# A change to a kernel

A Trainium2 kernel in Tile for eight cores. Each change is traced through the code before it is run; then its result is given, and at the end why.

## The inputs

From the reference program:

~~~python
D_MODEL = 2048
BATCH = 1
SEQ = 1024
DEPTH = 1
PLE_DIM = 256
ATTN_WIDTH = D_MODEL // 2
POOL_WIDTH = D_MODEL - ATTN_WIDTH
HEAD_DIM = 64
N_HEADS = ATTN_WIDTH // HEAD_DIM
N_KV_HEADS = max(1, N_HEADS // 8)
KV_GROUP = N_HEADS // N_KV_HEADS
WINDOW = 128
BLOCK = WINDOW
POOL_WINDOWS = (2, 4, 8, 16)
N_POOL_GROUPS = len(POOL_WINDOWS)
POOL_GROUP_DIM = POOL_WIDTH // N_POOL_GROUPS
REL_BUCKETS = 32
REL_MAX_DIST = 128
LN_EPS = 1e-5
DEEPNORM_ALPHA = (2.0 * DEPTH) ** 0.25
DEEPNORM_BETA = (8.0 * DEPTH) ** -0.25
Q_COLS = N_HEADS * HEAD_DIM
KV_COLS = N_KV_HEADS * HEAD_DIM
SPLIT_SIZES = (Q_COLS, KV_COLS, KV_COLS, ATTN_WIDTH, POOL_WIDTH, POOL_WIDTH)
SPLIT_POINTS = tuple(int(c) for c in np.cumsum(SPLIT_SIZES)[:-1])
IN_COLS = int(sum(SPLIT_SIZES))
kernel_name = "hymba_swa_sink_pool_deepnorm"
_drawn_inputs = setup_float32
def setup_float32(seed: int = 0) -> dict:
    key = jax.random.key(0)
    ks = jax.random.split(key, 14)
    f32 = jnp.float32
    x = jax.random.normal(ks[0], (BATCH, SEQ, D_MODEL), f32)
    p = jax.random.normal(ks[1], (DEPTH, BATCH, SEQ, PLE_DIM), f32)
    w_in = jax.random.normal(ks[2], (DEPTH, D_MODEL, IN_COLS), f32) * D_MODEL ** -0.5
    b_in = jax.random.normal(ks[3], (DEPTH, IN_COLS), f32) * 0.02
    w_out = jax.random.normal(ks[4], (DEPTH, D_MODEL, D_MODEL), f32) * (D_MODEL ** -0.5 * DEEPNORM_BETA)
    attn_sinks = jax.random.normal(ks[5], (DEPTH, N_HEADS), f32) * 0.5
    rel_bias = jax.random.normal(ks[6], (REL_BUCKETS, N_HEADS), f32) * 0.1
    w_pool = jax.random.normal(ks[7], (DEPTH, N_POOL_GROUPS, POOL_GROUP_DIM, POOL_GROUP_DIM), f32) * POOL_GROUP_DIM ** -0.5
    pool_scale = 1.0 + 0.1 * jax.random.normal(ks[8], (DEPTH, POOL_WIDTH), f32)
    w_ple = jax.random.normal(ks[9], (DEPTH, PLE_DIM, D_MODEL), f32) * PLE_DIM ** -0.5
    w_gate_ple = jax.random.normal(ks[10], (DEPTH, D_MODEL, D_MODEL), f32) * D_MODEL ** -0.5
    ln_gain = 1.0 + 0.02 * jax.random.normal(ks[11], (DEPTH, D_MODEL), f32)
    ln_bias = 0.02 * jax.random.normal(ks[12], (DEPTH, D_MODEL), f32)
    return {"x": x, "p": p, "w_in": w_in, "b_in": b_in, "w_out": w_out,
            "attn_sinks": attn_sinks, "rel_bias": rel_bias, "w_pool": w_pool,
            "pool_scale": pool_scale, "w_ple": w_ple, "w_gate_ple": w_gate_ple,
            "ln_gain": ln_gain, "ln_bias": ln_bias}
def setup_float32(seed=0):
    import zlib
    import numpy as np
    out = dict(_drawn_inputs(seed))
    spreads = {}
    factors = {'b_in': 8.0,
     'attn_sinks': 61.315,
     'rel_bias': 26.333,
     'pool_scale': 3.58,
     'ln_gain': 8.44,
     'ln_bias': 8.442}
    for name, (base, spread) in spreads.items():
        noise = np.random.default_rng([zlib.crc32(name.encode()), seed]).standard_normal(out[name].shape)
        drawn = base * np.exp(spread * noise) if base else spread * noise
        out[name] = __import__('jax').numpy.asarray(drawn.astype(out[name].dtype))
    for name, factor in factors.items():
        out[name] = (out[name] * factor).astype(out[name].dtype)
    return out
def setup_inputs():
    return {k: jnp.asarray(v).astype(jnp.bfloat16) for k, v in setup_float32(0).items()}
~~~

## The kernel

This version passes the check below.

~~~python
import numpy as np
import ml_dtypes
import concourse.bass as bass
import concourse.mybir as mybir
from concourse.libnrt import (
    PhysicalAddress,
    get_dma_mask_from_physical,
    logical_to_physical_core_id,
)
from concourse.kernels.custom_comms.operand import DstId, remote_transfer
BF = mybir.dt.bfloat16
F32 = mybir.dt.float32
ACT = mybir.ActivationFunctionType
ALU = mybir.AluOpType
AX = mybir.AxisListType
ALPHA = float(2.0**0.25)
NEG = -1e30
COL4 = ("core_b", "hbm")
OQ, OKV, OG, OU, OP = 0, 1024, 1280, 2304, 3328
C_ID, C_J, C_A, C_A0, C_AP, C_AH, C_PEN, C_W = 0, 128, 256, 384, 512, 528, 544, 545
def input_shard_spec():
    return {
        "x": (None, "core_a", None),
        "p": (None, None, "core_a", None),
        "w_out": (None, None, COL4),
        "w_gate_ple": (None, None, COL4),
        "w_ple": (None, None, COL4),
        "ln_gain": (None, COL4),
        "ln_bias": (None, COL4),
        "attn_sinks": (None, COL4),
        "rel_bias": (None, COL4),
        "w_pool": (None, COL4, None, None),
        "pool_scale": (None, COL4),
    }
def _constants():
    tab = np.zeros((8, 128, C_W), np.float32)
    t = np.arange(128)
    for pid in range(8):
        r, c = divmod(pid, 4)
        w = 2 ** (c + 1)
        lag = t[None, :] - t[:, None]
        inside = (lag >= 0) & (lag < w)
        eye = np.eye(128)
        main = inside / w - eye
        first = inside / np.minimum(t + 1, w)[None, :] - eye
        lagp = lag + 128
        prev = ((lagp >= 0) & (lagp < w)) / w
        tab[pid, :, C_ID : C_ID + 128] = eye
        tab[pid, :, C_J : C_J + 128] = eye[::-1]
        tab[pid, :, C_A : C_A + 128] = main
        tab[pid, :, C_A0 : C_A0 + 128] = first if r == 0 else main
        tab[pid, :, C_AP : C_AP + 16] = prev[:, :16]
        tab[pid, :, C_AH : C_AH + 16] = prev[:, :16] * (r == 1)
        tab[pid, :, C_PEN] = NEG if r == 0 else 0.0
    return tab.astype(ml_dtypes.bfloat16)
def _onehot():
    j = np.arange(384)
    d = 255 - j
    ok = (d >= 0) & (d < 128)
    df = np.maximum(d, 1).astype(np.float32)
    large = 16 + (np.log(df / np.float32(16)) / np.float32(np.log(8.0)) * np.float32(16)).astype(np.int32)
    b = np.where(d < 16, np.maximum(d, 0), np.minimum(large, 31))
    oh = np.zeros((33, 384), np.float32)
    oh[np.where(ok, b, 32), j] = 1.0
    return oh.astype(ml_dtypes.bfloat16)
def _routes(arm, targets):
    src = int(arm) % 128
    first = arm.logical - arm.logical % 8
    free, per, res = 0xFFFF, 16 // len(targets), []
    for t in targets:
        phys = logical_to_physical_core_id(first + t, arm.node_id_4, trn_type="TRN2")
        ok = get_dma_mask_from_physical(src, phys) & free
        mask = sum(1 << e for e in [e for e in range(16) if ok >> e & 1][:per])
        free &= ~mask
        pa = PhysicalAddress.from_phys(phys)
        res.append((t, DstId(rid=pa.rid, pnc=pa.pnc), mask))
    return res
def kernel(tc, ins, outs):
    nc = tc.nc
    out = outs[0]
    PE, V, S, G, SP = nc.tensor, nc.vector, nc.scalar, nc.gpsimd, nc.sync
    pid = nc.partition_id()
    c4 = pid % 4
    r2 = pid // 4
    hk = c4 // 2
    sp_pid = SP.partition_id()
    x, p, w_in, b_in = ins["x"], ins["p"], ins["w_in"], ins["b_in"]
    cst_d = nc.inline_tensor(_constants(), name="core_tables")
    id_d = nc.inline_tensor(np.eye(128).astype(ml_dtypes.bfloat16), name="identity")
    oh_d = nc.inline_tensor(_onehot(), name="bucket_onehot")
    l_d = nc.dram_tensor("hankel_lines", [4, 384], BF)
    with (
        tc.sbuf_pool(name="sb", bufs=1) as sb,
        tc.sbuf_pool(name="wk", bufs=2) as wk,
        tc.psum_pool(name="ps", bufs=1) as ps,
    ):
        def acc(name="acc"):
            return ps.tile([128, 512], F32, name=name, tag="acc", bufs=4)
        def tp(name="tp"):
            return ps.tile([128, 1024], BF, name=name, tag="tp", bufs=2)
        kv_all = sb.tile([128, 9, 256], BF, name="kv_all")
        uh_all = sb.tile([128, 8, 256], BF, name="uh_all")
        bT = sb.tile([128, 8, 512], BF, name="bT")
        aT = [sb.tile([128, 8, 256], BF, name=f"aT{h}") for h in range(2)]
        st_all = [sb.tile([128, 8, 12 if i == 3 else 6], F32, name=f"st_all{i}") for i in range(4)]
        obuf = [sb.tile([128, 2, 4, 512], BF, name=f"obuf{i}") for i in range(4)]
        shared = [kv_all[:, 1:9, :], uh_all[96:128], bT[:]] + [t[:] for t in aT + st_all + obuf]
        with (
            tc.collective(replica_groups=[list(range(8))], shared_outs=shared, sems=24) as cc,
            tc.manual_schedule(),
        ):
            s_kv, s_uh, s_b, s_a0, s_a1 = cc.sems[:5]
            s_a = [s_a0, s_a1]
            s_st = cc.sems[5:9]
            s_o = [cc.sems[9:14], cc.sems[14:19]]
            s_l = cc.sems[19:24]
            ident_t = sb.tile([128, 128], BF, name="ident")
            ident = ident_t[:]
            S.dma_start(out=ident, in_=id_d[:, :])
            wz = sb.tile([128, 512], BF, name="wz", tag="t1")
            V.memset(wz[:], 0.0)
            warm = acc("warm")
            for _ in range(5):
                PE.matmul(warm[:], lhsT=wz[:, 0:128], rhs=wz[:], start=True, stop=True)
            xn = sb.tile([128, 4, 2048], BF, name="xn", tag="big")
            wkv = sb.tile([128, 16, 256], BF, name="wkv", tag="w1")
            wu = sb.tile([128, 16, 256], BF, name="wu", tag="w2")
            wgp = sb.tile([128, 16, 256], BF, name="wgp")
            wq = sb.tile([128, 16, 256], BF, name="wq")
            wg = sb.tile([128, 16, 256], BF, name="wg")
            xv = x[0].rearrange("(i p) d -> p i d", p=128)
            wv = w_in[0].rearrange("(k p) n -> p k n", p=128)
            def ld_w(eng, t, col, k0, k1):
                eng.dma_start(out=t[:, k0:k1, :], in_=wv[:, k0:k1, col])
            def ld_x(a0, a1):
                SP.dma_start(out=xn[:, :, a0:a1], in_=xv[:, :, a0:a1])
            ucol = bass.ds(c4 * 256 + OU, 256)
            ld_x(0, 256)
            ld_x(256, 512)
            ld_w(SP, wu, ucol, 0, 4)
            ld_x(512, 1024)
            ld_w(SP, wu, ucol, 4, 8)
            ld_x(1024, 1536)
            ld_w(SP, wu, ucol, 8, 12)
            ld_x(1536, 2048)
            ld_w(SP, wkv, bass.ds(OKV, 256), 0, 8)
            ld_w(SP, wkv, bass.ds(OKV, 256), 8, 16)
            ld_w(SP, wu, ucol, 12, 16)
            cst = sb.tile([128, C_W], BF, name="cst")
            SP.dma_start(out=cst[:], in_=cst_d[bass.ds(pid, 1)].rearrange("o p f -> (o p) f"))
            cols = sb.tile([128, 8], BF, name="cols")
            for n, off in ((0, OQ), (2, OG), (4, OP)):
                SP.dma_start(
                    out=cols[:, n : n + 2],
                    in_=b_in[0, bass.ds(c4 * 256 + off, 256)].rearrange("(j p) -> p j", p=128),
                )
            SP.dma_start(out=cols[:, 6:8], in_=ins["pool_scale"][0].rearrange("(j p) -> p j", p=128))
            sink = sb.tile([128, 4], BF, name="sink")
            SP.dma_start(out=sink[:], in_=ins["attn_sinks"][0:1, :].broadcast_to([128, 4]))
            for k in (0, 8):
                ld_w(SP, wq, bass.ds(c4 * 256 + OQ, 256), k, k + 8)
            oh = sb.tile([33, 384], BF, name="oh")
            G.dma_start(out=oh[:], in_=oh_d[:, :])
            relb = sb.tile([33, 4], BF, name="relb")
            V.memset(relb[32:33, :], NEG)
            G.dma_start(out=relb[0:32, :], in_=ins["rel_bias"][:, :])
            kvb = sb.tile([128, 256], BF, name="kvb")
            G.dma_start(out=kvb[:], in_=b_in[0:1, OKV : OKV + 256].broadcast_to([128, 256]))
            V.memset(kv_all[:, 0, :], 0.0)
            mhalf = sb.tile([128, 1], F32, name="mhalf")
            V.memset(mhalf[:], -0.5)
            xT = sb.tile([128, 16, 512], BF, name="xT")
            xTo = sb.tile([128, 16, 128], BF, name="xTo", tag="t4")
            up = [acc("up0"), acc("up1")]
            def xpose(g):
                t = tp("xtp")
                for kk in range(2):
                    kd = 2 * g + kk
                    for i in range(4):
                        o = kk * 512 + i * 128
                        PE.transpose(t[:, o : o + 128], xn[:, i, kd * 128 : (kd + 1) * 128], ident)
                dst = xT[:, 2 * g : 2 * g + 2, :]
                src = t[:].rearrange("p (k t) -> p k t", k=2)
                if g % 2 == 0:
                    V.tensor_copy(out=dst, in_=src)
                else:
                    S.copy(out=dst, in_=src)
                G.tensor_copy(out=xTo[:, 2 * g : 2 * g + 2, :], in_=xT[:, 2 * g : 2 * g + 2, bass.ds(c4 * 128, 128)])
            def umm(g):
                for k in (2 * g, 2 * g + 1):
                    for i in range(4):
                        PE.matmul(
                            up[i // 2][:, (i % 2) * 256 : (i % 2) * 256 + 256],
                            lhsT=xT[:, k, i * 128 : (i + 1) * 128],
                            rhs=wu[:, k, :],
                            start=k == 0 and i % 2 == 0,
                            stop=k == 15,
                            skip_group_check=True,
                        )
            for g in range(8):
                xpose(g)
                if g > 0:
                    umm(g - 1)
                if g == 5:
                    lp = acc("lp")
                    PE.matmul(lp[0:4, 0:384], lhsT=relb[:], rhs=oh[:], start=True, stop=True)
                    ls = sb.tile([4, 384], BF, name="ls")
                    V.tensor_copy(out=ls[:], in_=lp[0:4, 0:384])
                    SP.dma_start(out=l_d[:, :], in_=ls[:])
                    hank = sb.tile([128, 4, 256], BF, name="hank", tag="t2")
                    l_ap = l_d[:, :]
                    SP.dma_start(
                        out=hank[:],
                        in_=bass.AP(tensor=l_ap.tensor, offset=l_ap.offset, ap=[[1, 128], [384, 4], [1, 256]]),
                    )
            kvp = acc("kvp")
            for k in range(16):
                PE.matmul(kvp[:, 0:256], lhsT=xTo[:, k, :], rhs=wkv[:, k, :], start=k == 0, stop=k == 15)
            kvo = sb.tile([128, 256], BF, name="kvo")
            V.tensor_add(out=kvo[:], in0=kvp[:, 0:256], in1=kvb[:])
            inc = cc.remote_dma_broadcast_einops(
                kv_all[:, 1:9, :], kvo[:], remote_sem=s_kv, repeat="R p f -> S p R f"
            )
            cc.wait_inc(s_kv, inc, acquire=[kv_all[:, 1:9, :]])
            umm(7)
            u = sb.tile([128, 4, 256], BF, name="u")
            for h2 in (1, 0):
                S.copy(out=u[:, 2 * h2 : 2 * h2 + 2, :], in_=up[h2][:].rearrange("p (i n) -> p i n", i=2))
            inc = cc.remote_dma_broadcast_einops(
                uh_all[96:128], u[96:128, 3, :], remote_sem=s_uh, repeat="R p f -> S p R f"
            )
            cc.wait_inc(s_uh, inc, acquire=[uh_all[96:128]])
            gain = sb.tile([128, 512], BF, name="gain")
            G.dma_start(out=gain[:], in_=ins["ln_gain"][0:1, :].broadcast_to([128, 512]))
            lnb = sb.tile([128, 512], BF, name="lnb", tag="t1")
            G.dma_start(out=lnb[:], in_=ins["ln_bias"][0:1, :].broadcast_to([128, 512]))
            for k in (0, 8):
                ld_w(SP, wg, bass.ds(c4 * 256 + OG, 256), k, k + 8)
            wpool = sb.tile([128, 2, 256], BF, name="wpool")
            SP.dma_start(out=wpool[:], in_=ins["w_pool"][0, 0].rearrange("(k p) n -> p k n", p=128))
            for k in (0, 8):
                ld_w(SP, wgp, bass.ds(c4 * 256 + OP, 256), k, k + 8)
            wgate = sb.tile([128, 16, 512], BF, name="wgate", tag="big")
            woutb = sb.tile([128, 8, 512], BF, name="woutb", tag="w1")
            wouta = sb.tile([128, 8, 512], BF, name="wouta", tag="w2")
            wple = sb.tile([128, 2, 512], BF, name="wple")
            xr = sb.tile([128, 4, 512], BF, name="xr", tag="t4")
            wgv = ins["w_gate_ple"][0].rearrange("(k p) n -> p k n", p=128)
            wov = ins["w_out"][0].rearrange("(k p) n -> p k n", p=128)
            SP.dma_start(out=wple[:], in_=ins["w_ple"][0].rearrange("(k p) n -> p k n", p=128))
            pn = sb.tile([128, 4, 256], BF, name="pn", tag="t2")
            SP.dma_start(out=pn[:], in_=p[0, 0].rearrange("(i p) d -> p i d", p=128))
            SP.dma_start(out=xr[:], in_=xv[:, :, bass.ds(c4 * 512, 512)])
            for k in (0, 8):
                SP.dma_start(out=wgate[:, k : k + 8, :], in_=wgv[:, k : k + 8, :])
            SP.dma_start(out=woutb[:], in_=wov[:, 8:16, :])
            SP.dma_start(out=wouta[:], in_=wov[:, 0:8, :])
            colf = sb.tile([128, 8], F32, name="colf")
            V.tensor_copy(out=colf[:], in_=cols[:])
            hcol = sb.tile([128, 8], F32, name="hcol")
            V.tensor_scalar_mul(out=hcol[:], in0=cols[:], scalar1=0.5)
            sinkf = sb.tile([128, 4], F32, name="sinkf")
            V.tensor_copy(out=sinkf[:], in_=sink[:])
            def proj(w, j, name):
                a = acc(name)
                for k in range(16):
                    PE.matmul(a[:], lhsT=w[:, k, j * 128 : (j + 1) * 128], rhs=xT[:, k, :], start=k == 0, stop=k == 15)
                return a
            def silu_a(a, n):
                th = wk.tile([128, 512], BF, name="th")
                S.activation(out=th[:], in_=a[:], func=ACT.Tanh, bias=hcol[:, n : n + 1], scale=0.5)
                hb = wk.tile([128, 512], F32, name="hb", tag="f512", bufs=3)
                S.activation(out=hb[:], in_=a[:], func=ACT.Identity, bias=hcol[:, n : n + 1], scale=0.5)
                return th, hb
            def silu_b(th, hb, dst):
                V.scalar_tensor_tensor(out=dst, in0=th[:], scalar=1.0, in1=hb[:], op0=ALU.add, op1=ALU.mult)
            qT = sb.tile([128, 2, 512], BF, name="qT")
            def qproj(j):
                a = proj(wq, j, "q")
                V.tensor_scalar(
                    out=qT[:, j, :], in0=a[:], scalar1=colf[:, j : j + 1], scalar2=0.125, op0=ALU.add, op1=ALU.mult
                )
            ksel = sb.tile([128, 5, 2, 64], BF, name="ksel")
            vsel = sb.tile([128, 5, 64], BF, name="vsel")
            for d in range(2):
                V.tensor_copy(out=ksel[:, :, d, :], in_=kv_all[:, bass.ds(r2 * 4, 5), bass.ds(hk * 64, 64)])
            V.tensor_copy(out=vsel[:], in_=kv_all[:, bass.ds(r2 * 4, 5), bass.ds(hk * 64 + 128, 64)])
            qproj(0)
            kT = sb.tile([128, 640], BF, name="kT")
            t = tp("ktp")
            for j in range(5):
                PE.transpose(t[:, j * 128 : (j + 1) * 128], ksel[:, j].rearrange("p a d -> p (a d)"), ident)
            V.tensor_copy(out=kT[:], in_=t[:, 0:640])
            bias = sb.tile([128, 4, 256], BF, name="bias")
            bias0 = sb.tile([128, 4, 256], BF, name="bias0")
            for h2 in range(2):
                bp = acc("bp")
                PE.matmul(
                    bp[:], lhsT=cst[:, C_J : C_J + 128], rhs=hank[:, 2 * h2 : 2 * h2 + 2, :], start=True, stop=True
                )
                V.tensor_copy(out=bias[:, 2 * h2 : 2 * h2 + 2, :], in_=bp[:].rearrange("p (h k) -> p h k", h=2))
            V.tensor_copy(out=bias0[:, :, 128:256], in_=bias[:, :, 128:256])
            V.tensor_scalar(
                out=bias0[:, :, 0:128], in0=bias[:, :, 0:128], scalar1=cst[:, C_PEN : C_PEN + 1], scalar2=None, op0=ALU.add
            )
            uh = sb.tile([128, 256], BF, name="uh")
            V.memset(uh[:], 0.0)
            V.tensor_copy(out=uh[96:128, :], in_=uh_all[96:128, bass.ds(c4, 1), :].rearrange("p o f -> p (o f)"))
            qproj(1)
            sg = sb.tile([128, 2, 512], BF, name="sg")
            sgp = sb.tile([128, 2, 512], BF, name="sgp")
            ao = [sb.tile([128, 2, 256], BF, name=f"ao{h}") for h in range(2)]
            prs = {}
            pTs = {}
            def scores(i):
                bb = bias0 if i == 0 else bias
                sc = [ps.tile([128, 2, 256], F32, name="sc", tag="sc", bufs=2) for _ in range(2)]
                for h in range(4):
                    lo = (h % 2) * 64
                    PE.matmul(
                        sc[h % 2][:, h // 2, :],
                        lhsT=qT[lo : lo + 64, h // 2, i * 128 : (i + 1) * 128],
                        rhs=kT[lo : lo + 64, i * 128 : i * 128 + 256],
                        start=True,
                        stop=True,
                    )
                ss = wk.tile([128, 4, 256], F32, name="ss")
                mx = wk.tile([128, 4], F32, name="mx")
                for h in range(4):
                    V.tensor_tensor_reduce(
                        out=ss[:, h, :],
                        in0=sc[h % 2][:, h // 2, :],
                        in1=bb[:, h, :],
                        scale=1.0,
                        scalar=sinkf[:, h : h + 1],
                        op0=ALU.add,
                        op1=ALU.max,
                        accum_out=mx[:, h : h + 1],
                    )
                prs[i] = ss, mx
            def softmax(i):
                ss, mx = prs[i]
                nm = wk.tile([128, 4], F32, name="nm")
                V.tensor_scalar_mul(out=nm[:], in0=mx[:], scalar1=-1.0)
                es = wk.tile([128, 4], F32, name="es")
                V.tensor_sub(out=es[:], in0=sinkf[:], in1=mx[:])
                den = wk.tile([128, 4], F32, name="den")
                pr = wk.tile([128, 4, 256], BF, name="pr")
                for h in range(4):
                    S.activation(
                        out=pr[:, h, :], in_=ss[:, h, :], func=ACT.Exp, bias=nm[:, h : h + 1], accum_out=den[:, h : h + 1]
                    )
                S.activation(out=es[:], in_=es[:], func=ACT.Exp)
                prs[i] = (pr, den, es)
            def normal(i):
                pr, den, es = prs[i]
                V.tensor_add(out=den[:], in0=den[:], in1=es[:])
                rd = wk.tile([128, 4], F32, name="rd")
                V.reciprocal(out=rd[:], in_=den[:])
                for h in range(4):
                    V.tensor_scalar(
                        out=pr[:, h, :], in0=pr[:, h, :], scalar1=rd[:, h : h + 1], scalar2=None, op0=ALU.mult
                    )
            def step(i, w, j, n, dst, before=()):
                a = proj(w, j, "g")
                for f in before:
                    f()
                scores(i)
                t = silu_a(a, n)
                softmax(i)
                silu_b(*t, dst)
                normal(i)
            def transp(i):
                pr = prs[i][0]
                t = tp("ptp")
                for h in range(4):
                    for kk in range(2):
                        o = (h * 2 + kk) * 128
                        PE.transpose(t[:, o : o + 128], pr[:, h, kk * 128 : (kk + 1) * 128], ident)
                pT = wk.tile([128, 4, 2, 128], BF, name="pT")
                S.copy(out=pT[:], in_=t[:].rearrange("p (h k q) -> p h k q", h=4, k=2))
                pTs[i] = pT
            def pv(i):
                pT = pTs[i]
                av = acc("av")
                for h in range(4):
                    lo = (h % 2) * 64
                    for kk in range(2):
                        PE.matmul(
                            av[lo : lo + 64, (h // 2) * 128 : (h // 2) * 128 + 128],
                            lhsT=vsel[:, i + kk, :],
                            rhs=pT[:, h, kk, :],
                            start=kk == 0,
                            stop=kk == 1,
                        )
                V.tensor_tensor(
                    out=ao[i // 2][:, :, (i % 2) * 128 : (i % 2) * 128 + 128],
                    in0=av[:, 0:256].rearrange("p (j q) -> p j q", j=2),
                    in1=sg[:, :, i * 128 : (i + 1) * 128],
                    op=ALU.mult,
                )
            def gather(src, dst, sem):
                for arm in tc.SwitchCoreId([mybir.EngineType.Pool], n=256):
                    rk = arm.logical % 8
                    c = rk % 4
                    cc.remote_dma_fused(
                        [
                            remote_transfer(
                                dst_ids=[d],
                                dma_engine_mask=m,
                                remote_sem=sem.sem,
                                src=src[:],
                                dst=dst[:, 2 * c : 2 * c + 2, :],
                            )
                            for _, d, m in _routes(arm, range(rk - c, rk - c + 4))
                        ]
                    )
                cc.wait_inc(sem, 16, acquire=[dst[:]])
            res = sb.tile([128, 4, 512], F32, name="res")
            def gate(i):
                ts = slice(i * 128, (i + 1) * 128)
                gp_ = acc("gate")
                for k in range(16):
                    PE.matmul(gp_[:], lhsT=xT[:, k, ts], rhs=wgate[:, k, :], start=k == 0, stop=k == 15)
                pp = acc("ple")
                for k in range(2):
                    PE.matmul(pp[:], lhsT=pT2[:, k, ts], rhs=wple[:, k, :], start=k == 0, stop=k == 1)
                th = wk.tile([128, 512], F32, name="gth", tag="f512", bufs=3)
                S.activation(out=th[:], in_=gp_[:], func=ACT.Tanh, scale=0.5)
                V.scalar_tensor_tensor(out=th[:], in0=th[:], scalar=1.0, in1=pp[:], op0=ALU.add, op1=ALU.mult)
                V.scalar_tensor_tensor(out=res[:, i, :], in0=xr[:, i, :], scalar=ALPHA, in1=th[:], op0=ALU.mult, op1=ALU.add)
            step(0, wg, 0, 2, sg[:, 0, :])
            step(1, wg, 1, 3, sg[:, 1, :])
            pT2 = sb.tile([128, 2, 512], BF, name="pT2")
            t = tp("petp")
            for k in range(2):
                for i in range(4):
                    o = (k * 4 + i) * 128
                    PE.transpose(t[:, o : o + 128], pn[:, i, k * 128 : (k + 1) * 128], ident)
            S.mul(out=pT2[:], in_=t[:].rearrange("p (k t) -> p k t", k=2), mul=0.5)
            step(2, wgp, 0, 4, sgp[:, 0, :], [lambda: transp(0)])
            step(3, wgp, 1, 5, sgp[:, 1, :], [lambda: pv(0), lambda: transp(1)])
            diff = sb.tile([128, 2, 512], BF, name="diff")
            for ch in range(2):
                dp = acc("dp")
                cs = slice(ch * 128, ch * 128 + 128)
                for i in range(4):
                    o = i * 128
                    am = C_A0 if i == 0 else C_A
                    PE.matmul(dp[:, o : o + 128], lhsT=u[:, i, cs], rhs=cst[:, am : am + 128], start=True, stop=False)
                    ex = uh[:, cs] if i == 0 else u[:, i - 1, cs]
                    ea = C_AH if i == 0 else C_AP
                    PE.matmul(dp[:, o : o + 16], lhsT=ex, rhs=cst[:, ea : ea + 16], start=False, stop=True)
                V.tensor_copy(out=diff[:, ch, :], in_=dp[:])
            gate(0)
            pv(1)
            gather(ao[0], aT[0], s_a[0])
            transp(2)
            bo = sb.tile([128, 2, 512], BF, name="bo")
            for j in range(2):
                mp = acc("mp")
                for ch in range(2):
                    PE.matmul(
                        mp[:], lhsT=wpool[:, ch, j * 128 : (j + 1) * 128], rhs=diff[:, ch, :], start=ch == 0, stop=ch == 1
                    )
                V.scalar_tensor_tensor(
                    out=bo[:, j, :], in0=mp[:], scalar=colf[:, 6 + j : 7 + j], in1=sgp[:, j, :], op0=ALU.mult, op1=ALU.mult
                )
            gather(bo, bT, s_b)
            gate(1)
            pv(2)
            transp(3)
            gate(2)
            pv(3)
            gather(ao[1], aT[1], s_a[1])
            ys = {}
            def outproj(i):
                halves = 2 if i == 3 else 1
                w = 512 // halves
                y = wk.tile([128, 512], F32, name="y")
                st = wk.tile([128, halves * 6], F32, name=f"st{halves}")
                for h in range(halves):
                    c = slice(h * w, h * w + w)
                    op_ = acc("op")
                    for k in range(8):
                        PE.matmul(
                            op_[:, 0:w], lhsT=bT[:, k, i * 128 : (i + 1) * 128], rhs=woutb[:, k, c], start=k == 0, stop=False
                        )
                    for k in range(8):
                        PE.matmul(
                            op_[:, 0:w],
                            lhsT=aT[i // 2][:, k, (i % 2) * 128 : (i % 2) * 128 + 128],
                            rhs=wouta[:, k, c],
                            start=False,
                            stop=k == 7,
                        )
                    V.tensor_add(out=y[:, c], in0=op_[:, 0:w], in1=res[:, i, c])
                    V.bn_stats(out=st[:, h * 6 : h * 6 + 6], in_=y[:, c])
                inc = cc.remote_dma_broadcast_einops(
                    st_all[i][:], st[:], remote_sem=s_st[i], repeat="R p f -> S p R f"
                )
                cc.wait_inc(s_st[i], inc, acquire=[st_all[i][:]])
                ys[i] = y
            zs = {}
            def norm_a(i):
                y = ys[i]
                n = 12 if i == 3 else 6
                sts = wk.tile([128, 4, n], F32, name=f"sts{n}")
                V.tensor_copy(out=sts[:], in_=st_all[i][:, bass.ds(r2 * 4, 4), :])
                mv = wk.tile([128, 2], F32, name="mv")
                V.bn_aggr(out=mv[:], in_=sts[:].rearrange("p c s -> p (c s)"))
                ve = wk.tile([128, 1], F32, name="ve")
                V.tensor_scalar_add(out=ve[:], in0=mv[:, 1:2], scalar1=1e-5)
                rs = wk.tile([128, 1], F32, name="rs")
                G.tensor_tensor(out=rs[:], in0=ve[:], in1=mhalf[:], op=ALU.pow)
                z = wk.tile([128, 512], F32, name="z", tag="f512", bufs=3)
                for c in parts(i):
                    V.scalar_tensor_tensor(
                        out=z[:, c], in0=y[:, c], scalar=mv[:, 0:1], in1=gain[:, c], op0=ALU.subtract, op1=ALU.mult
                    )
                zs[i] = (z, rs)
            def parts(i):
                return [slice(0, 256), slice(256, 512)] if i == 3 else [slice(0, 512)]
            def norm_b(i):
                z, rs = zs[i]
                for n, c in enumerate(parts(i)):
                    o = obuf[i][:, 0, 0, c]
                    V.scalar_tensor_tensor(out=o, in0=z[:, c], scalar=rs[:], in1=lnb[:, c], op0=ALU.mult, op1=ALU.add)
                    for arm in tc.SwitchCoreId([mybir.EngineType.Pool], n=256):
                        rk = arm.logical % 8
                        if rk == 0:
                            cc.wait_inc(s_o[0][i + n], 3 * 16, acquire=[obuf[i][:, 0, 1:4, c]])
                            cc.wait_inc(s_o[1][i + n], 4 * 8, acquire=[obuf[i][:, 1, :, c]])
                            continue
                        ((_, d, m),) = _routes(arm, [0])
                        cc.remote_dma_fused(
                            [
                                remote_transfer(
                                    dst_ids=[d],
                                    dma_engine_mask=m,
                                    remote_sem=s_o[rk // 4][i + n].sem,
                                    src=o,
                                    dst=obuf[i][:, rk // 4, rk % 4, c],
                                )
                            ],
                            local_sem=s_l[i + n],
                        )
                        cc.wait_inc(s_l[i + n], bin(m).count("1"), acquire_for_writing=[o])
            ov = out[0].rearrange("(r i p) d -> i r p d", r=2, p=128)
            def store(i, r, eng, rank):
                with tc.If(rank == 0):
                    for c in parts(i):
                        eng.dma_start(
                            out=ov[i, r].rearrange("p (c d) -> p c d", c=4)[:, :, c], in_=obuf[i][:, r, :, c]
                        )
            def norm(i):
                norm_a(i)
                norm_b(i)
            outproj(0)
            norm(0)
            store(0, 0, SP, sp_pid)
            store(0, 1, SP, sp_pid)
            outproj(1)
            outproj(2)
            norm(1)
            store(1, 0, SP, sp_pid)
            store(1, 1, SP, sp_pid)
            norm(2)
            gate(3)
            outproj(3)
            store(2, 0, SP, sp_pid)
            store(2, 1, SP, sp_pid)
            norm(3)
            store(3, 0, SP, sp_pid)
            store(3, 1, S, pid)
~~~

## The check

Each version is built for the chip and then run in the instruction-level simulator with its race detector on. The run must end, and the outputs must be finite and agree with the reference within bounds. A version can fail by a data race, a semaphore race, a deadlock, NaN or inf, wrong values, a read of memory that it has not written, or a refusal by the build. The simulator fills memory that was never written with NaN and refuses most reads of bytes that still belong to an earlier tile. Tile gives a tile its slot at its first write; tiles of one tag take their slots in the order in which the code first writes them, while other ready work may be reordered; a deadlock over slots is found when the kernel is built.

## Change 1, to the kernel above

~~~diff
--- before.py
+++ after.py
@@ -63,10 +63,10 @@
     oh = np.zeros((33, 384), np.float32)
     oh[np.where(ok, b, 32), j] = 1.0
     return oh.astype(ml_dtypes.bfloat16)
-def _routes(arm, targets):
+def _routes(arm, targets, most=16):
     src = int(arm) % 128
     first = arm.logical - arm.logical % 8
-    free, per, res = 0xFFFF, 16 // len(targets), []
+    free, per, res = 0xFFFF, min(most, 16 // len(targets)), []
     for t in targets:
         phys = logical_to_physical_core_id(first + t, arm.node_id_4, trn_type="TRN2")
         ok = get_dma_mask_from_physical(src, phys) & free
@@ -104,7 +104,9 @@
         aT = [sb.tile([128, 8, 256], BF, name=f"aT{h}") for h in range(2)]
         st_all = [sb.tile([128, 8, 12 if i == 3 else 6], F32, name=f"st_all{i}") for i in range(4)]
         obuf = [sb.tile([128, 2, 4, 512], BF, name=f"obuf{i}") for i in range(4)]
-        shared = [kv_all[:, 1:9, :], uh_all[96:128], bT[:]] + [t[:] for t in aT + st_all + obuf]
+        spare = sb.tile([128, 2, 2], BF, name="spare")
+        V.memset(spare[:], 0.0)
+        shared = [spare[:, 1, :], kv_all[:, 1:9, :], uh_all[96:128], bT[:]] + [t[:] for t in aT + st_all + obuf]
         with (
             tc.collective(replica_groups=[list(range(8))], shared_outs=shared, sems=24) as cc,
             tc.manual_schedule(),
@@ -474,6 +476,7 @@
             pv(3)
             gather(ao[1], aT[1], s_a[1])
             ys = {}
+            stats_done = {}
             def outproj(i):
                 halves = 2 if i == 3 else 1
                 w = 512 // halves
@@ -495,7 +498,7 @@
                             stop=k == 7,
                         )
                     V.tensor_add(out=y[:, c], in0=op_[:, 0:w], in1=res[:, i, c])
-                    V.bn_stats(out=st[:, h * 6 : h * 6 + 6], in_=y[:, c])
+                    stats_done[i] = V.bn_stats(out=st[:, h * 6 : h * 6 + 6], in_=y[:, c])
                 inc = cc.remote_dma_broadcast_einops(
                     st_all[i][:], st[:], remote_sem=s_st[i], repeat="R p f -> S p R f"
                 )
@@ -523,36 +526,42 @@
                 return [slice(0, 256), slice(256, 512)] if i == 3 else [slice(0, 512)]
             def norm_b(i):
                 z, rs = zs[i]
-                for n, c in enumerate(parts(i)):
-                    o = obuf[i][:, 0, 0, c]
+                srcs = [obuf[i][:, 0, 0, c] for c in parts(i)]
+                for c, o in zip(parts(i), srcs):
                     V.scalar_tensor_tensor(out=o, in0=z[:, c], scalar=rs[:], in1=lnb[:, c], op0=ALU.mult, op1=ALU.add)
-                    for arm in tc.SwitchCoreId([mybir.EngineType.Pool], n=256):
-                        rk = arm.logical % 8
-                        if rk == 0:
-                            cc.wait_inc(s_o[0][i + n], 3 * 16, acquire=[obuf[i][:, 0, 1:4, c]])
-                            cc.wait_inc(s_o[1][i + n], 4 * 8, acquire=[obuf[i][:, 1, :, c]])
-                            continue
-                        ((_, d, m),) = _routes(arm, [0])
+                for arm in tc.SwitchCoreId([mybir.EngineType.Pool], n=256):
+                    rk = arm.logical % 8
+                    ((_, d, m),) = _routes(arm, [0], 8)
+                    for n, (c, o) in enumerate(zip(parts(i), srcs)):
                         cc.remote_dma_fused(
                             [
                                 remote_transfer(
                                     dst_ids=[d],
                                     dma_engine_mask=m,
                                     remote_sem=s_o[rk // 4][i + n].sem,
-                                    src=o,
-                                    dst=obuf[i][:, rk // 4, rk % 4, c],
+                                    src=o if rk else spare[:, 0, :],
+                                    dst=obuf[i][:, rk // 4, rk % 4, c] if rk else spare[:, 1, :],
                                 )
                             ],
                             local_sem=s_l[i + n],
                         )
-                        cc.wait_inc(s_l[i + n], bin(m).count("1"), acquire_for_writing=[o])
+                        if rk == 0:
+                            cc.wait_inc(s_o[0][i + n], 4 * 8, acquire=[obuf[i][:, 0, 1:4, c]])
+                            cc.wait_inc(s_o[1][i + n], 4 * 8, acquire=[obuf[i][:, 1, :, c]])
             ov = out[0].rearrange("(r i p) d -> i r p d", r=2, p=128)
-            def store(i, r, eng, rank):
+            def store(i, r, eng, rank, after=None):
                 with tc.If(rank == 0):
                     for c in parts(i):
-                        eng.dma_start(
+                        ins_ = eng.dma_start(
                             out=ov[i, r].rearrange("p (c d) -> p c d", c=4)[:, :, c], in_=obuf[i][:, r, :, c]
                         )
+                        if after is not None:
+                            tc.add_manual_dep(
+                                ins_.ins,
+                                after.ins.name,
+                                mybir.DependencyInfo(mybir.DependencyClass.Sync, mybir.DependencyReason.DATA),
+                                reason="the last statistics go first",
+                            )
             def norm(i):
                 norm_a(i)
                 norm_b(i)
@@ -561,15 +570,17 @@
             store(0, 0, SP, sp_pid)
             store(0, 1, SP, sp_pid)
             outproj(1)
-            outproj(2)
             norm(1)
             store(1, 0, SP, sp_pid)
             store(1, 1, SP, sp_pid)
+            outproj(2)
             norm(2)
             gate(3)
             outproj(3)
-            store(2, 0, SP, sp_pid)
-            store(2, 1, SP, sp_pid)
+            store(2, 0, SP, sp_pid, stats_done[3])
+            store(2, 1, SP, sp_pid, stats_done[3])
             norm(3)
             store(3, 0, SP, sp_pid)
             store(3, 1, S, pid)
+            for n in range(5):
+                cc.wait_inc(s_l[n], 8, acquire_for_writing=[obuf[min(n, 3)][:, 0, 0, :]], block_collective=True)
~~~

### Trace

1. Hunks in order.
 - `_routes` gains `most=16`, so `per = min(most, 16 // len(targets))`.
 - A new tile `spare` [128, 2, 2] BF, memset by VectorE. `spare[:, 1, :]` joins `shared`.
 - A new dict `stats_done` holds the last `bn_stats` of each `outproj`.
 - `norm_b` now does both VectorE writes first, then one switch per `i`. Every rank sends on an 8-engine mask; rank 0 sends `spare[:, 0, :]` to `spare[:, 1, :]`. Rank 0 waits for `4 * 8` on `s_o[0]`. The local `s_l` wait leaves the arm.
 - `store` gains `after`, a manual Sync edge.
 - `outproj(2)` moves behind `norm(1)` and its stores. `store(2, ...)` takes `stats_done[3]`. Five `s_l` waits close the kernel.

2. `_routes`. The gathers call it with four targets: min(16, 4) = 4, unchanged, so their `wait_inc(sem, 16)` still matches four sources of 4. `norm_b` passes one target and 8, giving per = 8. The old waits show the eligible engines: `3 * 16` from ranks 1–3 means 16 each, and `4 * 8` from ranks 4–7 means 8 each. Cut to 8, ranks 1–7 therefore each give exactly 8.

3. Does rank 0 find 8 engines towards itself? The body of `get_dma_mask_from_physical` is not printed. The gathers already route a core to itself, but only 4 engines are needed there. Ranks 1–3 reach their target over all 16, and a core's own SBUF needs no longer route. The Trainium skill gives each core 16 DMA engines. Nothing printed limits the self route below 8; this count is the least directly supported one.

4. Remote counts. For `i = 0`, `n = 0`: ranks 0, 1, 2, 3 add 8 each to rank 0's `s_o[0][0]`, making 32 = `4 * 8`. Ranks 4–7 add 32 to `s_o[1][0]`. For `i = 2` the index is 2, with the same sums. For `i = 3` the indices are 3 and 4. No index is used twice, and each wait needs every increment that can reach its semaphore, so no subset of engines can satisfy it early. The skill's DMA page warns about two DMAs sharing a semaphore with a partial threshold; here the threshold is the full total. No semaphore race follows.

5. Local counts. Each send adds 8 to `s_l[i + n]`, on rank 0 too because it now sends. The closing loop waits 8 on `s_l[0]` to `s_l[4]`. Every rank makes exactly five sends, so all five waits are met on all eight cores. Without rank 0's dummy they would hang there; the dummy is what makes the common wait legal.

6. Removing the `s_l` wait from the arm: may anything overwrite `o` while the DMA reads it? `o` is `obuf[i][:, 0, 0, c]`. Each `obuf{i}` is its own bufs=1 tile, its slot (0, 0) is written once by VectorE, and remote senders use `rk % 4` in 1..3 for row 0 and row 1 for ranks 4–7. Nothing writes slot (0, 0) later. For `i = 3` the second half's write precedes the switch and hits disjoint columns. The source is stable until the closing wait.

7. The closing `n = 3` wait names all of `obuf[3][:, 0, 0, :]` although the `n = 4` send may still read columns 256–511. Does that permit a write? No instruction writes there afterwards, and `n = 4` is waited for next. It closes.

8. Writes to `spare[:, 1, :]`. Five dummy sends on rank 0 hit the same bytes. Can two overlap? After the `i = 0` send, the same Pool arm executes `cc.wait_inc(s_o[0][i + n], 4 * 8, ...)`, whose 32 contains the dummy's own 8. The skill states that the full increment means the data has landed, so the next send, issued after the wait, is ordered. For `i = 3` the wait sits inside the `n` loop, so the `n = 0` dummy lands before the `n = 1` dummy starts. On other ranks `if rk` chooses the real operands, so nothing writes their spare.

9. First bytes of `spare`: `V.memset(spare[:], 0.0)` writes both halves ahead of the collective. The dummy reads `spare[:, 0, :]`, which makes Pool depend on that same memset; the destination half is covered by the same instruction. Nobody reads `spare[:, 1, :]`. The operands are both [128, 2] BF in SBUF, legal for a DMA.

10. Space. Single-buffered tiles, counting each shared tag once, come to 180352 bytes per partition with small tiles padded to 32. The `wk` rings add 4·512·2·3 = 6144 for `f512`, 8192 for `ss`, 4096 each for `pr`, `pT` and `y`, 2048 for `th`, and 1280 for small ones: 29952. The sum is 210304. `spare` adds 32, giving 210336, below the limit of about 208 KiB.

11. Deadlock through rank 0's Pool wait. At `norm(1)` rank 0 waits for all ranks' chunk 1. These ranks need chunk 1 statistics, which rank 0 sent in `outproj(1)`, earlier in program order. Chunk 2 statistics come after on every rank, and no rank needs them for `norm(1)`. At `norm(3)`, `outproj(3)` has already sent. For `n = 0` and then `n = 1`, other ranks send both without a wait. No cycle appears.

12. Rings under the new order. `y` has two slots: `y0` is read by `norm_a(0)`, `y2` takes its slot afterwards, and `y3` follows `y1`, read in `norm(1)`. Fewer are live than before. `f512` has three: `z1`, `z2`, then `gth` of `gate(3)`, then `z3`; each earlier user is consumed by VectorE before the reuse. The `acc` ring alternates PE fills and VectorE or ScalarE drains in the same written order.

13. The manual edge. `stats_done[3]` is set by the second `bn_stats` of `outproj(3)`, called before `store(2, ...)`, so the key exists. Passing the store first and the statistics' name second fits a store that depends on an earlier VectorE instruction. SP has only `store(3, 0)` behind it, and the statistics do not depend on any store. If the edge meant the opposite direction, the effect cannot be settled from the printed lines; the reason text and the name argument support the first reading. The edge crosses into `tc.If`, as the data edge on `obuf` already does.

14. Data of the stores. Rank 0's `acquire=[obuf[i][:, 0, 1:4, c]]` and `[obuf[i][:, 1, :, c]]` precede the SP and ACT reads, and slot (0, 0) is VectorE's own write. The values are the same chunks to the same places as before, so no numeric change follows.

15. Weighing. Counts, ordering, slots and space all close. The riskiest new access is the repeated dummy write to `spare[:, 1, :]`, closed by the 32-count wait inside rank 0's arm. What remains is the self-route mask and the builder's handling of the manual edge, neither shown to fail. The forecast is a pass.

Verdict before the run: it passes the check (chance of passing: 76 in 100).

### Result

The version failed with a data race.

~~~text
concourse.bass_interp.WorkerRaceCondition: Worker process crashed during simulation: 1 (exit code 1)
Worker 1 raised bass_rust.RaceCondition: Multi-core race on spare_125: prior op issued by core 0, current op issued by core 0 (detected on core 0)
WRITE(spare_125) without proper synchronization with prior op WRITE(spare_125) that updates collective_9_88 to 8, but this WRITE only waited on collective_9_88 >= 0.
Prior Instruction I-1684 :  PL RemoteDMAHostgenTriggerAnt wait:S[monotonic_255]>=R[Pool_monotonic_255_cnt] out=[dt.bfloat16@spare_125_set+2:[[4, 128], [1, 2]]] in=[dt.bfloat16@spare_125_set:[[4, 128], [1, 2]]] local_sem_update=SyncUpdate(sync_type='semaphore', id=120, ant_name='collective_19_88', update_mode='sem-add-imm', update_value=8, update_reg=None) dma_engine_masks=[255] alu_ops=[0] n_srcs=[1] n_dsts=[1] dst_core_ids=[4] dst_routing_ids=[0] dst_write_sems=[110] dst_write_sem_names=['collective_9_88'] src_core_ids=[256] src_read_sems=[256] src_read_sem_names=['']  layer=timed_kernel
Current Instruction I-2043 :  PL RemoteDMAHostgenTriggerAnt wait:S[monotonic_255]>=R[Pool_monotonic_255_cnt] out=[dt.bfloat16@spare_125_set+2:[[4, 128], [1, 2]]] in=[dt.bfloat16@spare_125_set:[[4, 128], [1, 2]]] local_sem_update=SyncUpdate(sync_type='semaphore', id=121, ant_name='collective_20_88', update_mode='sem-add-imm', update_value=8, update_reg=None) dma_engine_masks=[255] alu_ops=[0] n_srcs=[1] n_dsts=[1] dst_core_ids=[4] dst_routing_ids=[0] dst_write_sems=[111] dst_write_sem_names=['collective_10_88'] src_core_ids=[256] src_read_sems=[256] src_read_sem_names=['']  layer=timed_kernel
Prior Instruction Traceback:
File "kernel.py", line 569, in kernel
norm(0)
File "kernel.py", line 567, in norm
norm_b(i)
File "kernel.py", line 536, in norm_b
cc.remote_dma_fused(
~~~

## Trying a fix

On core 0, I-2043 (the dummy send of `norm(1)`, remote semaphore `collective_10_88`) writes the same two columns of `spare` as I-1684 (that of `norm(0)`). I-1684 adds 8 to `collective_9_88`, which is `s_o[0][0]`, and I-2043 waited on it only for 0. Step 8 takes `cc.wait_inc(s_o[0][i + n], 4 * 8, ...)` for a Pool wait, but it only declares a count: accesses of its `acquire=` buffers wait, and these are parts of `obuf`. The line at fault is `dst=... else spare[:, 1, :]`, reused by all five sends, the two of `norm_b(3)` included. A repair can order the writes or separate them. Separate bytes, indexed by `i + n`, need no order, whereas adding `spare` to `acquire=` would tie rank 0's sends to other ranks' chunks.

~~~diff
--- before.py
+++ after.py
@@ -105,7 +105,7 @@
         st_all = [sb.tile([128, 8, 12 if i == 3 else 6], F32, name=f"st_all{i}") for i in range(4)]
         obuf = [sb.tile([128, 2, 4, 512], BF, name=f"obuf{i}") for i in range(4)]
-        spare = sb.tile([128, 2, 2], BF, name="spare")
+        spare = sb.tile([128, 6, 2], BF, name="spare")
         V.memset(spare[:], 0.0)
-        shared = [spare[:, 1, :], kv_all[:, 1:9, :], uh_all[96:128], bT[:]] + [t[:] for t in aT + st_all + obuf]
+        shared = [spare[:, 1:6, :], kv_all[:, 1:9, :], uh_all[96:128], bT[:]] + [t[:] for t in aT + st_all + obuf]
         with (
             tc.collective(replica_groups=[list(range(8))], shared_outs=shared, sems=24) as cc,
@@ -541,5 +541,5 @@
                                     remote_sem=s_o[rk // 4][i + n].sem,
                                     src=o if rk else spare[:, 0, :],
-                                    dst=obuf[i][:, rk // 4, rk % 4, c] if rk else spare[:, 1, :],
+                                    dst=obuf[i][:, rk // 4, rk % 4, c] if rk else spare[:, 1 + i + n, :],
                                 )
                             ],
~~~

The index `1 + i + n` takes 1, 2, 3, then 4 and 5, so no two dummy sends share a byte, and row 0 stays a source that is only read. `spare` grows from 8 to 24 bytes per partition, still inside its padded 32. All counts stay: 32 on each `s_o`, 8 on each `s_l`. The remaining risk is a later fault that the early stop hid, in the closing waits or the manual edge; a pass is likelier. Chance of passing: 84 in 100.

The patched version passed the check.

The run confirms the patch: the race on `spare` is gone, and the other hunks, the manual edge and the five closing waits included, raised nothing. It was not run on a chip. The patch cures the fault by giving each dummy send its own bytes. It adds no order and gives up no part of the change, and `spare` stays within its padded 32 bytes. No other printed place needs mending.

## Why change 1 failed

The rule that decides the case comes from the tools' source: a `cc.wait_inc` without `block_collective=True`, on one of `cc.sems`, makes this core's later accesses to its `acquire=` buffers wait and does not itself hold a send that touches none of them. Until the change, these lines needed no more: rank 0 took `continue` and sent nothing, and each send of the other ranks had its own slice of `obuf`.

On a chip no value would change: both writes carry the same zeros from `spare[:, 0, :]`, and nothing reads the target. Only the checker objects.

The trace in hindsight. Step 8 went wrong. It asked the right question, whether two of the five dummy sends can overlap, and closed it with "the next send, issued after the wait, is ordered". The code prints the contrary hint: the call takes an `acquire=` list, and the change itself adds `block_collective=True` only to the five closing waits, so the calls in the arm are the non-blocking kind.

Step 11 rests on the same error with "rank 0's Pool wait"; Pool does not wait there, though its finding of no deadlock stands. Step 15 named the very access that failed as the riskiest and closed it with the same false line.

Step 3's doubt is settled by the message: `dma_engine_masks=[255]` shows eight engines for the self route. Step 12's `y` order holds in the patched version too. Step 10 has a slip in one product: 4·512·2·3 is 12288, while the three `f512` slots take 4·512·3 = 6144, so its sum and its finding stand.

To carry over. When repeated remote sends write the same bytes, check that something orders each send after the previous landing, for instance a wait that holds the sends; otherwise give each send its own bytes. A `cc.wait_inc` without `block_collective=True` orders this core's later accesses to its `acquire=` operands; do not count on it to hold a send that touches none of them.
